# A change to a kernel

A Trainium2 kernel in Tile. Each change is traced through the code before it is run; then its result is given, and at the end why.

## The inputs

From the reference program:

~~~python
D_MODEL = 1024
BATCH = 1
SEQ = 1024
DEPTH = 1
CHUNK = 64
MIX_WIDTH = D_MODEL
M_WIDTH = MIX_WIDTH // 2
M_HEADS = 4
M_HD = M_WIDTH // M_HEADS
M_CONV = 4
R_WIDTH = MIX_WIDTH - M_WIDTH
R_HD = 64
R_HEADS = R_WIDTH // R_HD
R_DECAY_LR = 64
R_A_LR = 64
R_G_LR = 128
M_SIZES = (M_WIDTH, M_WIDTH, M_WIDTH, M_WIDTH, M_HEADS, M_HEADS)
R_SIZES = (R_WIDTH, R_WIDTH, R_WIDTH, R_DECAY_LR, R_A_LR, R_G_LR)
M_COLS = sum(M_SIZES)
R_COLS = sum(R_SIZES)
IN_COLS = M_COLS + R_COLS
X_HEADS = 4
X_HD = D_MODEL // X_HEADS
N_MEM = 256
N_EXPERTS = 32
TOP_K = 4
D_FF = D_MODEL
SWIGLU_LIMIT = 7.0
SWIGLU_ALPHA = 1.702
MOE_BLOCK = 128
LN_EPS = 1e-5
HEAD_NORM_EPS = 1e-5
RWKV_GN_EPS = 64e-5
DN_ALPHA = (2 * DEPTH) ** 0.25
DN_BETA = (8 * DEPTH) ** -0.25
kernel_name = 'hybrid_mlstm_rwkv7_moe_encoder'
~~~

The reference program's inputs, by name, type and shape:

~~~text
x: float32 [1, 1024, 1024]
mem: float32 [1, 256, 1024]
ln0_g: float32 [1024]
ln0_b: float32 [1024]
w_in: float32 [1, 1024, 3848]
m_conv_w: float32 [1, 4, 1024]
m_conv_b: float32 [1, 1024]
m_ig_b: float32 [1, 4]
m_fg_b: float32 [1, 4]
m_norm_g: float32 [1, 512]
r_mu: float32 [1, 1792]
r_w0: float32 [1, 512]
r_w2: float32 [1, 64, 512]
r_a0: float32 [1, 512]
r_a2: float32 [1, 64, 512]
r_g2: float32 [1, 128, 512]
r_kk: float32 [1, 512]
r_ka: float32 [1, 512]
r_rk: float32 [1, 512]
r_gn_g: float32 [1, 512]
r_gn_b: float32 [1, 512]
w_out: float32 [1, 1024, 1024]
ln1_g: float32 [1, 1024]
ln1_b: float32 [1, 1024]
x_wq: float32 [1, 1024, 1024]
x_wkv: float32 [1, 1024, 2048]
x_wo: float32 [1, 1024, 1024]
ln2_g: float32 [1, 1024]
ln2_b: float32 [1, 1024]
moe_wr: float32 [1, 1024, 32]
moe_br: float32 [1, 32]
moe_w1: float32 [1, 32, 1024, 2048]
moe_b1: float32 [1, 32, 2048]
moe_w2: float32 [1, 32, 1024, 1024]
moe_b2: float32 [1, 32, 1024]
ln3_g: float32 [1, 1024]
ln3_b: float32 [1, 1024]
~~~

## The kernel

This version passes the check below. Parts that the changes do not touch are left out, as marked.

~~~python
import math
from contextlib import contextmanager
import concourse.bass as bass
import concourse.tile as tile
from concourse import mybir
from concourse.masks import make_identity
F32 = mybir.dt.float32
F32R = mybir.dt.float32r
BF16 = mybir.dt.bfloat16
I32 = mybir.dt.int32
AF = mybir.ActivationFunctionType
ALU = mybir.AluOpType
AX = mybir.AxisListType
PSUM = bass.MemoryType.PSUM
DRAM = bass.MemoryType.DRAM
P = 128
S = 1024
D = 1024
NT = S // P
KT = D // P
DN_ALPHA = 2.0 ** 0.25
# ... lines 22 to 30 left out
def make_ctx(nc, tc, const, psum):
    K = Ctx()
    K.nc, K.tc, K.const = nc, tc, const
    K.ident = const.tile([P, P], F32, name="ident")
    make_identity(nc, K.ident)
    K.eps = const.tile([P, 4], F32, name="eps")
# ... lines 37 to 41 left out
class Order:
# ... lines 43 to 58 left out
    def when(self, condition):
        last = dict(self._last)
# ... lines 61 to 65 left out
    def either(self, condition, then, other):
        last = dict(self._last)
# ... lines 68 to 92 left out
    def add(self, rank, gen, delay=0.0):
# ... lines 94 to 123 left out
class Model:
# ... lines 125 to 129 left out
    def add(self, rank, gen, delay=0.0):
# ... lines 131 to 163 left out
        self.last = max(self.last, t)
    def start(self, t):
        return t[2] if t[4] is None else max(t[2], self.rings[t[4]][0])
    def run(self):
        self.order.watch = self
        while self.tasks:
# ... lines 170 to 194 left out
            else:
                wait = self.last + HOP if self.last > self.now else self.now + r[1]
# ... lines 197 to 206 left out
    K.nc.scalar.copy(out=hi, in_=src)
    K.nc.vector.tensor_tensor(out=lo, in0=src, in1=hi, op=ALU.subtract)
# ... lines 209 to 211 left out
    for row, name, n in ((R_MU, "r_mu", 14), (R_CB, "m_conv_b", 8), (R_MG, "m_norm_g", 4),
                         (R_W0, "r_w0", 4), (R_A0, "r_a0", 4), (R_KK, "r_kk", 4),
                         (R_KA, "r_ka", 4), (R_RK, "r_rk", 4), (R_GG, "r_gn_g", 4),
                         (R_GB, "r_gn_b", 4)):
# ... lines 216 to 218 left out
    ps = psum.tile([P, 512], F32, name="cc_ps", tag="tp")
    nc.tensor.transpose(out=ps[:, :N_ROWS], in_=raw, identity=K.ident[:N_ROWS, :N_ROWS])
    K.cc = K.const.tile([P, N_ROWS], F32, name="cc")
    nc.vector.tensor_copy(K.cc, ps[:, :N_ROWS])
    K.omu = K.const.tile([P, 14], F32, name="omu")
    nc.vector.tensor_scalar(out=K.omu, in0=K.cc[:, R_MU:R_MU + 14], scalar1=-1.0, scalar2=1.0,
                            op0=ALU.mult, op1=ALU.add)
    K.oka = K.const.tile([P, 4], F32, name="oka")
# ... lines 227 to 230 left out
    K.nc.sync.dma_start(out=t, in_=ap.rearrange("(o n) -> o n", o=1).broadcast_to([P, n]))
# ... lines 232 to 242 left out
def layer_norm(K, pool, out, xin, g, b, eps_col=0):
# ... lines 244 to 249 left out
    rs = pool.tile([P, 2], F32, name="ln_rs", tag="ln_rs", bufs=4)
# ... lines 251 to 256 left out
def transpose_split(K, psum, src, hT, lT, col):
    nc = K.nc
    for q in range(2):
        ps = psum.tile([P, 512], F32, name="tp", tag="tp", bufs=2)
        for j in range(4):
            k = q * 4 + j
            nc.tensor.transpose(out=ps[:, j * P:(j + 1) * P], in_=src[:, k * P:(k + 1) * P],
                                identity=K.ident)
# ... lines 265 to 267 left out
    nc.tensor.matmul(out, ah, bh, start=start, stop=False)
    nc.tensor.matmul(out, ah, bl, start=False, stop=False)
    nc.tensor.matmul(out, al, bh, start=False, stop=stop)
def rstd_steps(T, out, var, eps, eps_col):
    K, nc = T.K, T.nc
# ... lines 273 to 280 left out
def norm_rows(T, x, st=None):
# ... lines 282 to 289 left out
    rs = T.tile([P, 2], "ln_rs", 3)
# ... lines 291 to 302 left out
    def __init__(self, K, pool, w, c0, raws=3, bufs=3):
# ... lines 304 to 308 left out
        nc.scalar.copy(out=self.h, in_=raw)
        nc.vector.tensor_tensor(out=self.l, in0=raw, in1=self.h, op=ALU.subtract)
def proj_cm(K, ps, W, xh, xl, n=512, ks=range(KT)):
# ... lines 312 to 320 left out
def phase_ln0(K, A, h_d, hTh, hTl, pool, psum):
    plain, xs = K.nc, []
    K.nc = nc = Order(K.tc, plain, ("tensor", "scalar", "vector", "gpsimd"))
    nc.scalar.preload_act_table_set("natural_log_exp_and_others")
    for i in range(NT):
        xs.append(pool.tile([P, D], F32, name="xt", tag="xt", bufs=NT))
# ... lines 327 to 330 left out
    def tile_of(i):
# ... lines 332 to 337 left out
        rs = pool.tile([P, 3], F32, name="ln_rs", tag="ln_rs", bufs=NT)
# ... lines 339 to 358 left out
            ps = psum.tile([P, 512], F32, name="tp", tag="tp", bufs=2)
# ... lines 360 to 369 left out
    K.nc = plain
# ... lines 371 to 378 left out
    K.headones = const.tile([P, P], F32, name="headones")
# ... lines 380 to 382 left out
    K.fc = const.tile([P, 4, NT], F32, name="fc")
    K.mask3 = const.tile([P, 3, P], F32, name="mask3")
# ... lines 385 to 388 left out
    K.maskb = const.tile([P, 4, P], BF16, name="maskb")
# ... lines 390 to 392 left out
    K.identb = const.tile([P, P], BF16, name="identb")
    nc.vector.tensor_copy(K.identb, K.ident)
    K.bsel = const.tile([4, 4, P], F32, name="bsel")
# ... lines 396 to 398 left out
    K.ones4 = const.tile([4, P], F32, name="ones4")
    nc.gpsimd.memset(K.ones4, 1.0)
    K.bselb = const.tile([96, 4, P], BF16, name="bselb")
# ... lines 402 to 404 left out
    K.onesb = const.tile([96, P], BF16, name="onesb")
    nc.gpsimd.memset(K.onesb, 1.0)
    K.gub = const.tile([96, S], BF16, name="gub")
    K.gwb = const.tile([96, S], BF16, name="gwb")
class Mixer:
    def __init__(self, K, A, O, hTh, hTl, wpool, psum):
        self.K, self.A, self.O = K, A, O
        self.hTh, self.hTl, self.wpool, self.psum = hTh, hTl, wpool, psum
        self.w_in = A["w_in"][0]
    def tmp(self, rows=P):
# ... lines 415 to 417 left out
        ps = self.psum.tile([P, S], F32, name="pj", tag="pj")
# ... lines 419 to 425 left out
        K, A, nc, pool = self.K, self.A, self.K.nc, self.pool
# ... lines 427 to 437 left out
    def rwkv_pair(self, p):
        K, O, nc, pool, psum, tmp, proj = self.K, self.O, self.K.nc, self.pool, self.psum, self.tmp, self.proj
# ... lines 440 to 445 left out
        gT = tmp()
        for h2 in range(2):
# ... lines 448 to 461 left out
        for h2 in range(2):
# ... lines 463 to 514 left out
        for h2 in range(2):
            hs = slice(h2 * 512, (h2 + 1) * 512)
            bp = psum.tile([P, 512], F32, name="ax", tag="ax")
# ... lines 518 to 532 left out
    def gates(self):
        K, A, nc, pool, psum, tmp = self.K, self.A, self.K.nc, self.pool, self.psum, self.tmp
# ... lines 535 to 543 left out
        ps = psum.tile([P, S], F32, name="pj", tag="pj")
# ... lines 545 to 581 left out
        K.ge = K.const.tile([P, NT, 3, 4], F32, name="ge")
        for h in range(2):
            ps = psum.tile([P, 4, 96], F32, name="gps", tag="ax")
            for c in range(4):
                nc.tensor.transpose(out=ps[:, c, :], in_=G[:, (h * 4 + c) * P:(h * 4 + c + 1) * P],
                                    identity=K.ident[:96, :96])
# ... lines 588 to 595 left out
        ps = psum.tile([P, 32], F32, name="aps", tag="ax")
        nc.tensor.matmul(ps, K.ones4, abd.rearrange("p a b -> p (a b)"), start=True, stop=True)
        K.ga = K.const.tile([P, 4, NT], F32, name="ga")
        nc.vector.tensor_copy(K.ga, ps.rearrange("p (a b) -> p a b", a=4))
    def mlstm_heads(self):
        K, O, nc, pool = self.K, self.O, self.K.nc, self.pool
# ... lines 602 to 613 left out
        K, O, nc, tmp = self.K, self.O, self.K.nc, self.tmp
# ... lines 615 to 639 left out
        K, O, nc = self.K, self.O, self.K.nc
# ... lines 641 to 664 left out
    def inverse_pair(self, p, td, pool):
# ... lines 666 to 669 left out
        TT = pool.tile([P, NU, P], F32, name="TT", tag="TT", bufs=2)
# ... lines 671 to 693 left out
        nc.scalar.copy(out=Wt[32:64], in_=wps[32:64])
        nc.scalar.copy(out=Wt[96:128], in_=wps[96:128])
# ... lines 696 to 702 left out
        nc.scalar.mul(out=TT[0:32, :, 32:64], in_=xps[0:32], mul=-1.0)
        nc.scalar.mul(out=TT[64:96, :, 96:128], in_=xps[64:96], mul=-1.0)
        nc.scalar.mul(out=Tc64[32:64, :, 0:32], in_=xps[32:64], mul=-1.0)
# ... lines 706 to 724 left out
    def run(self, dr):
        K, tc = self.K, self.K.tc
        with tc.tile_pool(reuse_waits="tile", name="projr", bufs=1) as self.pool:
# ... lines 728 to 737 left out
        with tc.tile_pool(reuse_waits="tile", name="projm", bufs=1) as self.pool, tc.tile_pool(reuse_waits="tile", name="inv", bufs=1) as inv:
# ... lines 739 to 745 left out
        K.nc = plain
# ... lines 747 to 750 left out
class Chunks:
    def __init__(self, K, A, O, h_d, h1_d):
        self.K, self.A, self.O, self.h_d, self.h1_d = K, A, O, h_d, h1_d
    def run(self):
        K, A, tc = self.K, self.A, self.K.tc
        plain = K.nc
        with tc.tile_pool(reuse_waits="tile", name="che", bufs=1, side="right") as self.early, tc.tile_pool(reuse_waits="tile", name="ch", bufs=1) as pool, tc.tile_pool(reuse_waits="tile", name="chp", bufs=1, space=PSUM) as psum:
# ... lines 758 to 777 left out
        K.nc = plain
    def tile(self, shape, name, bufs, dt=F32):
        return (self.early if name in EARLY else self.pool).tile(shape, dt, name=name, tag=name, bufs=bufs)
    def bank(self, tag, bufs, shape=(P, 512)):
        return self.psum.tile(list(shape), F32, name=tag, tag=tag, bufs=bufs)
# ... lines 783 to 786 left out
    def load_r(self, c):
        B = self.r[c] = Ctx()
# ... lines 789 to 796 left out
    def load_m(self, c):
        B = self.m[c] = Ctx()
# ... lines 799 to 801 left out
        K, nc = self.K, self.nc
# ... lines 803 to 818 left out
        K, nc = self.K, self.nc
# ... lines 820 to 855 left out
    def chain(self):
        K, nc = self.K, self.nc
        heads = [(p, i, slice((2 * p + i) * 64, (2 * p + i + 1) * 64)) for p in range(4) for i in range(2)]
        self.load_t(0)
        for c in range(NT):
            yield lambda: self.prepared >= c
            B, first, Z, ar, TT = self.r[c], c == 0, self.Z, self.ar[c], self.TT[c]
# ... lines 863 to 882 left out
            yp = from_state(1)
# ... lines 884 to 896 left out
            if c < NT - 1:
# ... lines 898 to 904 left out
                if not first:
# ... lines 906 to 908 left out
            y2 = self.bank("rc", 2)
# ... lines 910 to 921 left out
    def rwkv_out(self, c, y):
        K, nc = self.K, self.nc
# ... lines 924 to 927 left out
        nc.vector.tensor_tensor(out=y, in0=y, in1=st[:, 0].unsqueeze(2).broadcast_to([P, 8, 64]), op=ALU.subtract)
# ... lines 929 to 935 left out
        nc.vector.tensor_tensor(out=y, in0=y, in1=st[:, 2].unsqueeze(2).broadcast_to([P, 8, 64]), op=ALU.mult)
        yield 0.0, 1.0
        yield "tp"
        tp = self.bank("tp", 1, (P, 4, P))
        yf = y.rearrange("p a b -> p (a b)")
        for p in range(4):
            nc.tensor.transpose(out=tp[:, p], in_=yf[:, p * P:(p + 1) * P], identity=K.ident)
        mx = self.tile([P, 4, P], "mxr", 1)
        for p in range(4):
            nc.scalar.activation(out=mx[:, p], in_=tp[:, p], func=AF.Identity, scale=K.cc[:, R_GG + p:R_GG + p + 1],
                                 bias=K.cc[:, R_GB + p:R_GB + p + 1])
# ... lines 947 to 954 left out
    def mlstm(self):
        K, nc, ge = self.K, self.nc, self.K.ge
        for c in range(NT):
            yield lambda: self.chained >= c - 2
            B, first, tcs = self.m[c], c == 0, slice(c * P, (c + 1) * P)
            yield "tp"
            va = self.tile([P, 4, 129], "va", 1)
            tp = self.bank("tp", 1, (P, 4, P))
            for h in range(4):
                nc.tensor.transpose(out=tp[:, h], in_=B.v[:, h], identity=K.ident)
            nc.gpsimd.memset(va[:, :, 128:129], 1.0)
            nc.scalar.copy(out=va[:, :, 0:128], in_=tp)
            wb = self.tile([96, 4, P], "wb", 1, BF16)
            nc.gpsimd.tensor_tensor(out=wb, in0=K.bselb, in1=K.gwb[:, tcs].unsqueeze(1).broadcast_to([96, 4, P]),
                                    op=ALU.mult)
            if c < NT - 1:
                wv = self.tile([P, 4, 129], "wv", 1)
                nc.gpsimd.tensor_tensor(out=wv, in0=va, in1=ge[:, c, 2, :].unsqueeze(2).broadcast_to([P, 4, 129]),
# ... lines 973 to 976 left out
            tp = self.bank("tp", 1, (P, 4, P))
            for h in range(4):
                nc.tensor.transpose(out=tp[:, h], in_=B.k[:, h], identity=K.ident)
            nc.scalar.copy(out=kt, in_=tp)
            yield 0.5, 0.0, 1.0
            yield "m"
            ep = self.bank("m", 2)
            flat = lambda t: t.rearrange("p a b -> p (a b)")
            nc.tensor.matmul(ep, K.gub[:, tcs], flat(K.bselb), start=True, stop=False)
            nc.tensor.matmul(ep, K.onesb, flat(wb), start=False, stop=False)
            nc.tensor.matmul(ep, K.identb, flat(K.maskb), start=False, stop=True)
# ... lines 988 to 991 left out
            sp = self.bank("m", 2)
# ... lines 993 to 999 left out
            for g in range(2):
                gs = slice(2 * g, 2 * g + 2)
                if not first:
                    yield "m"
                    o2 = self.bank("m", 2, (P, 2, 129))
# ... lines 1005 to 1011 left out
                o1 = self.bank("m", 2, (P, 2, 129))
# ... lines 1013 to 1015 left out
                if first:
                    nc.scalar.copy(out=num[:, gs], in_=o1)
# ... lines 1018 to 1020 left out
            if c < NT - 1:
                self.load_m(c + 1)
                for g in range(2):
                    yield "m"
                    dp = self.bank("m", 2, (P, 2, 129))
# ... lines 1026 to 1028 left out
                    if first:
# ... lines 1030 to 1037 left out
    def mlstm_out(self, c, num):
        K, nc = self.K, self.nc
# ... lines 1040 to 1051 left out
        rs = self.tile([P, 3, 4], "mrs", 2)
        nc.vector.tensor_tensor(out=rs[:, 2], in0=mv[:, :, 1], in1=r, op=ALU.mult)
        nc.vector.tensor_tensor(out=rs[:, 2], in0=rs[:, 2], in1=r, op=ALU.mult)
        yield 0.0, 2.0
        yield from rstd_steps(self, rs[:, 0], rs[:, 2], 1e-5, 0)
        nc.vector.tensor_tensor(out=rs[:, 0], in0=rs[:, 0], in1=r, op=ALU.mult)
        nc.vector.scalar_tensor_tensor(out=rs[:, 1], in0=mv[:, :, 0], scalar=-1.0, in1=rs[:, 0], op0=ALU.mult,
# ... lines 1059 to 1061 left out
        for h in range(4):
            nc.scalar.activation(out=hs[:, h], in_=num[:, h, 0:128], func=AF.Identity, scale=rs[:, 0, h:h + 1],
                                 bias=rs[:, 1, h:h + 1])
        yield 0.0, 1.0
        yield "tp"
        tp = self.bank("tp", 1, (P, 4, P))
        for h in range(4):
            nc.tensor.transpose(out=tp[:, h], in_=hs[:, h], identity=K.ident)
# ... lines 1070 to 1075 left out
    def project(self):
        K, nc, W = self.K, self.nc, self.W
        for c in range(NT):
            yield lambda: self.weighted and min(self.rwkv_done, self.mlstm_done) >= c and self.normed >= c - 2
            mh, ml = self.mix[c]
            rt = self.tile([P, D], "resid", 2)
            nc.sync.dma_start(out=rt, in_=self.h_d[c * P:(c + 1) * P, :])
            yield 0.0, 1.0
            for n in range(2):
                ns = slice(n * 512, (n + 1) * 512)
                op = self.bank("op", 1)
                for k in range(KT):
                    nc.tensor.matmul(op, mh[:, k], W[0][:, k, ns], start=(k == 0), stop=False)
                    nc.tensor.matmul(op, mh[:, k], W[1][:, k, ns], start=False, stop=False)
                    nc.tensor.matmul(op, ml[:, k], W[0][:, k, ns], start=False, stop=(k == KT - 1))
                    yield 0.65, 0.0
                nc.vector.scalar_tensor_tensor(out=rt[:, ns], in0=rt[:, ns], scalar=DN_ALPHA, in1=op, op0=ALU.mult,
# ... lines 1093 to 1097 left out
        K, nc = self.K, self.nc
# ... lines 1099 to 1101 left out
class Attention:
    def __init__(self, K, A, R, O, h1_d):
        self.K, self.A, self.R, self.O, self.h1_d = K, A, R, O, h1_d
    def run(self):
        K, tc, plain = self.K, self.K.tc, self.K.nc
        K.nc = self.nc = Order(tc, plain, ATTN_ORDERED)
# ... lines 1108 to 1110 left out
        with pool("wk") as wk:
            self.psum, kvt, self.pool = prep.__enter__(), kvT.__enter__(), kv.__enter__()
            self.kv = [kvt.tile([P, 2 * KT, 256], F32R, name=f"kv{i}") for i in range(2)]
            self.WK = [wk.tile([P, KT, D], F32R, name=f"WK{i}") for i in range(2)]
# ... lines 1115 to 1121 left out
            with pool("vw") as vw:
                self.VW = [vw.tile([P, KT, D], F32R, name=f"VW{i}") for i in range(2)]
# ... lines 1124 to 1130 left out
                self.keep = pool("keepr", side="right")
                self.R.setup(self.keep.__enter__())
                with pool("at") as self.pool, pool("atp", space=PSUM) as self.psum:
                    self.tiles()
        K.nc = plain
    def tile(self, shape, name, bufs, dt=F32):
        return self.pool.tile(shape, dt, name=name, tag=name, bufs=bufs)
    def bank(self, tag, bufs, shape=(P, 512)):
        return self.psum.tile(list(shape), F32, name=tag, tag=tag, bufs=bufs)
    def memory(self):
        K, nc, pool = self.K, self.nc, self.pool
        mem = []
        for i in range(2):
            mem.append(self.tile([P, KT, P], "w_raw", 3).rearrange("p k n -> p (k n)"))
# ... lines 1145 to 1147 left out
        for i in range(2):
            for q in range(2):
                yield "tp"
                ps = self.bank("tp", 3)
                for j in range(4):
                    k = q * 4 + j
                    nc.tensor.transpose(out=ps[:, j * P:(j + 1) * P], in_=mem[i][:, k * P:(k + 1) * P],
                                        identity=K.ident)
                cs = slice(i * P, i * P + P)
# ... lines 1157 to 1159 left out
        for c in range(2 * KT):
            if c + 1 < 2 * KT:
                W.append(Wcols(K, pool, self.A["x_wkv"][0], (c + 1) * P, 3, 2))
            yield "pr"
            ps = self.bank("pr", 4)[:, :256]
# ... lines 1165 to 1168 left out
    def query_weights(self, pool):
        K, nc = self.K, self.nc
        wq = self.A["x_wq"][0].rearrange("(k p) n -> p k n", p=P)
        raw = []
        def load(h):
            raw.append(pool.tile([P, KT, 256], F32, name="wq", tag="wq", bufs=2))
            nc.sync.dma_start(out=raw[h], in_=wq[:, :, h * 256:(h + 1) * 256])
        load(0)
        for h in range(4):
# ... lines 1178 to 1180 left out
            T = [pool.tile([P, 2, D], F32R, name=n, tag=n, bufs=2) for n in ("wqh", "wql")]
            for d in range(2):
                for q in range(2):
                    yield "tp"
                    ps = self.bank("tp", 3)
                    for j in range(4):
                        nc.tensor.transpose(out=ps[:, j * P:(j + 1) * P],
                                            in_=raw[h][:, q * 4 + j, d * P:(d + 1) * P], identity=K.ident)
                    qs = slice(q * 512, q * 512 + 512)
                    split(K, T[0][:, d, qs], T[1][:, d, qs], ps)
                    yield 0.5, 0.0, 1.5
            self.wqT[h] = T
            self.nT = h + 1
    def score_weights(self):
        K, nc = self.K, self.nc
        for h in range(4):
            yield lambda: self.nT > h and self.nk >= 2 * h + 2
            T = self.wqT[h]
            for c2 in range(4):
                yield "pr"
                ps = self.bank("pr", 4, (P, 2, 256))
                for j in range(2):
                    cs = slice((2 * c2 + j) * P, (2 * c2 + j + 1) * P)
                    for d in range(2):
                        kh, kl = self.kv[0][:, 2 * h + d], self.kv[1][:, 2 * h + d]
                        nc.tensor.matmul(ps[:, j], T[0][:, d, cs], kh, start=d == 0, stop=False)
                        nc.tensor.matmul(ps[:, j], T[0][:, d, cs], kl, start=False, stop=False)
                        nc.tensor.matmul(ps[:, j], T[1][:, d, cs], kh, start=False, stop=d == 1)
                hs = slice(h * 256, (h + 1) * 256)
# ... lines 1210 to 1212 left out
    def output_weights(self):
        K, nc = self.K, self.nc
        raws = []
        for r in range(KT):
            raw = self.tile([P, KT, P], "w_raw", 3).rearrange("p k n -> p (k n)")
            nc.sync.dma_start(out=raw, in_=self.A["x_wo"][0][r * P:(r + 1) * P, :])
            raws.append(raw)
# ... lines 1220 to 1230 left out
    def value_weights(self):
        K, nc = self.K, self.nc
        for h in range(4):
            ps = [self.bank("pr", 4) for i in range(4)]
            for d in range(2):
                yield lambda: self.nO >= 2 * h + d + 1
                wh, wl = self.wo[2 * h + d]
                for m in range(2):
                    vh, vl = (t[:, KT + 2 * h + d, m * P:(m + 1) * P] for t in self.kv)
                    for n in range(2):
                        ns = slice(n * 512, (n + 1) * 512)
                        o = ps[2 * m + n]
                        nc.tensor.matmul(o, vh, wh[:, ns], start=d == 0, stop=False)
                        nc.tensor.matmul(o, vh, wl[:, ns], start=False, stop=False)
                        nc.tensor.matmul(o, vl, wh[:, ns], start=False, stop=d == 1)
                        if d == 1:
                            split(K, self.VW[0][:, 2 * h + m, ns], self.VW[1][:, 2 * h + m, ns], o)
                        yield 0.65, 0.0
                self.nV = 2 * h + d + 1
    def tiles(self):
        K, A = self.K, self.A
        self.g = bcast_rows(K, self.pool, A["ln2_g"][0], D, "ln2g")
# ... lines 1253 to 1258 stand in the diff
        self.w.add(3, self.project())
        self.w.add(0, self.R.biases(self, A), 12.0)
        self.w.run()
    def load_tiles(self):
        for i in range(2):
            yield from self.load_h(i)
    def load_h(self, i):
        K, nc = self.K, self.nc
        hh, hl = self.h[i] = [self.tile([P, KT, P], n, 2, F32R) for n in ("hh", "hl")]
        for q in range(2):
            qs = slice(q * 4, q * 4 + 4)
# ... lines 1270 to 1274 left out
            tp = self.bank("tp", 2, (P, 4, P))
            for j in range(4):
                nc.tensor.transpose(out=tp[:, j], in_=raw[:, j], identity=K.ident)
# ... lines 1278 to 1280 left out
    def scores(self):
        K, nc, WK = self.K, self.nc, self.WK
        for i in range(NT):
            yield lambda: self.loaded >= i and self.projected >= i - 2
            hh, hl = self.h[i]
            sp = self.bank("sp", 1, (P, D))
            for n in range(2):
                ns = slice(n * 512, (n + 1) * 512)
                for k in range(KT):
                    nc.tensor.matmul(sp[:, ns], hh[:, k], WK[0][:, k, ns], start=(k == 0), stop=False)
                    nc.tensor.matmul(sp[:, ns], hh[:, k], WK[1][:, k, ns], start=False, stop=False)
                    nc.tensor.matmul(sp[:, ns], hl[:, k], WK[0][:, k, ns], start=False, stop=(k == KT - 1))
# ... lines 1293 to 1303 left out
            for h in range(4):
                nc.scalar.activation(out=pr[:, h], in_=s4[:, h], func=AF.Exp, scale=SCORE_SCALE,
                                     bias=st[:, 0, h:h + 1], accum_out=st[:, 1, h:h + 1])
            self.w.add(0, self.softmax(i, pr, st), 1.7)
            yield 0.0, 1.7
    def softmax(self, i, pr, st):
        K, nc = self.K, self.nc
# ... lines 1311 to 1317 left out
        for q in range(2):
            yield "tp"
            tp = self.bank("tp", 2, (P, 4, P))
            for n in range(4):
                c = q * 4 + n
                nc.tensor.transpose(out=tp[:, n], in_=pf[:, c * P:(c + 1) * P], identity=K.ident)
# ... lines 1324 to 1327 left out
    def project(self):
        K, nc, W = self.K, self.nc, self.VW
        for i in range(NT):
            yield lambda: self.scored >= i and self.done >= i - 2
            th, tl = self.p[i]
            rt, st = self.tile([P, D], "h2", 2), None
            nc.sync.dma_start(out=rt, in_=self.h1_d[i * P:(i + 1) * P, :])
            yield 0.0, 1.0
            for n in range(2):
                ns = slice(n * 512, (n + 1) * 512)
                op = self.bank("pr", 2)
                for k in range(KT):
                    nc.tensor.matmul(op, th[:, k], W[0][:, k, ns], start=(k == 0), stop=False)
                    nc.tensor.matmul(op, th[:, k], W[1][:, k, ns], start=False, stop=False)
                    nc.tensor.matmul(op, tl[:, k], W[0][:, k, ns], start=False, stop=(k == KT - 1))
                    yield 0.65, 0.0
                nc.vector.scalar_tensor_tensor(out=rt[:, ns], in0=rt[:, ns], scalar=DN_ALPHA, in1=op, op0=ALU.mult,
                                               op1=ALU.add)
                if i == NT - 1:
                    if n == 0:
                        st = self.tile([P, 2, 6], "ln_st", 3)
                    nc.vector.bn_stats(out=st[:, n, :], in_=rt[:, ns])
# ... lines 1350 to 1357 left out
NE = 32
NDUMP = 128
LIMIT = 7.0
SW_ALPHA = 1.702
class Router:
    def __init__(self, K, A, keep, h2_d, acc_d):
        nc = K.nc
        self.K, self.h2_d, self.acc_d = K, h2_d, acc_d
        self.wr = keep.tile([P, KT, NE], F32, name="wr")
        nc.sync.dma_start(out=self.wr, in_=A["moe_wr"][0].rearrange("(k p) e -> p k e", p=P))
        self.br = bcast_rows(K, keep, A["moe_br"][0], NE, "br")
        z = keep.tile([P, P], F32, name="zrow")
        nc.gpsimd.memset(z, 0.0)
        for t in (h2_d, acc_d):
            nc.sync.dma_start(out=t[S:S + NDUMP, :].rearrange("r (a n) -> r a n", a=KT),
                              in_=z.unsqueeze(1).broadcast_to([P, KT, P]))
    def setup(self, keep):
        K, nc = self.K, self.K.nc
        self.cols = keep.tile([P, NT, NE, 6], BF16, name="cols")
        iof = keep.tile([P, 2 * P], F32, name="iof")
        flat = iof.rearrange("p (a b) -> p a b", a=NT)
        nc.gpsimd.iota(flat, pattern=[[1, NT], [0, NE]], base=0, channel_multiplier=0,
                       allow_small_or_imprecise_dtypes=True)
        nc.gpsimd.tensor_copy(self.cols[:, :, :, 0], flat)
        nc.gpsimd.iota(flat, pattern=[[0, NT], [0, NE]], base=0, channel_multiplier=1,
                       allow_small_or_imprecise_dtypes=True)
        nc.gpsimd.tensor_copy(self.cols[:, :, :, 1], flat)
        nc.gpsimd.memset(self.cols[:, :, :, 2], 1.0)
        self.iota = keep.tile([P, 2 * P], BF16, name="iota")
# ... lines 1387 to 1389 left out
        self.iota4 = keep.tile([P, 4, 32], F32, name="iota4")
        nc.gpsimd.iota(self.iota4, pattern=[[0, 4], [1, 32]], base=0, channel_multiplier=0,
                       allow_small_or_imprecise_dtypes=True)
        self.tri = keep.tile([P, P], BF16, name="tri")
# ... lines 1394 to 1396 left out
        self.ones = keep.tile([P, P], BF16, name="ones")
        nc.gpsimd.memset(self.ones, 1.0)
        self.row1 = keep.tile([P, NE], F32, name="row1")
        nc.gpsimd.memset(self.row1, 1.0)
        self.dump = keep.tile([P, 1], F32, name="dump")
        nc.gpsimd.iota(self.dump, pattern=[[0, 1]], base=-S, channel_multiplier=-1,
                       allow_small_or_imprecise_dtypes=True)
        self.dump4 = keep.tile([P, 1], F32, name="dump4")
        self.quarter = keep.tile([P, 1], F32, name="quarter")
        for g in range(4):
            rs = slice(32 * g, 32 * g + 32)
            nc.gpsimd.iota(self.dump4[rs], pattern=[[0, 1]], base=-S, channel_multiplier=-1,
# ... lines 1409 to 1427 stand in the diff
                for r in range(3):
                    nc.sync.dma_start(out=raw[32 * r:32 * r + 32, :], in_=A[name][0][:, cs])
                yield 0.0, 3.0
                for r in range(3):
                    rs = slice(32 * r, 32 * r + 32)
                    nc.scalar.copy(out=part, in_=raw)
                    yield 0.0, 0.8
                    nc.vector.tensor_copy(t[rs, cs], part[rs])
# ... lines 1436 to 1438 left out
    def emit(self, T, i, h2):
        K, nc = self.K, T.nc
        rows = slice(i * P, (i + 1) * P)
        queue = nc.gpsimd if i >= NT - 2 else nc.scalar
        queue.dma_start(out=self.h2_d[rows, :], in_=h2)
        hT = T.tile([P, KT, P], "h2T", 1) if i < NT - 1 else T.tile([P, 4, 256], "prob", 1).rearrange(
            "p h (a t) -> p (h a) t", a=2)
        for q in range(2):
            yield "tp"
            tp = T.bank("tp", 2, (P, 4, P))
            for n in range(4):
                c = q * 4 + n
                nc.tensor.transpose(out=tp[:, n], in_=h2[:, c * P:(c + 1) * P], identity=K.ident)
            nc.scalar.copy(out=hT[:, q * 4:q * 4 + 4], in_=tp)
            yield 0.5, 0.0, 1.0
        yield 0.0, 0.8
        yield "lg"
        lp = T.bank("lg", 2)
        for k in range(KT):
            nc.tensor.matmul(lp[:, :NE], hT[:, k], self.wr[:, k], start=(k == 0), stop=(k == KT - 1))
        small = lambda n, w=NE: T.tile([P, w], n, 2)
        b = lambda t: t.broadcast_to([P, NE])
        lg = small("lg")
        nc.vector.tensor_tensor(out=lg, in0=lp[:, :NE], in1=self.br, op=ALU.add)
        top = small("top", 8)
        nc.vector.max(out=top, in_=lg)
        v1, v4 = top[:, 0:1], top[:, 3:4]
        gt, eq, ce, ex = small("gt"), small("eq"), small("ce"), small("ex")
        nc.vector.tensor_tensor(out=gt, in0=lg, in1=b(v4), op=ALU.is_gt)
        nc.vector.tensor_tensor(out=eq, in0=lg, in1=b(v4), op=ALU.is_equal)
        need = small("need", 2)
        nc.vector.tensor_reduce(out=need[:, 0:1], in_=gt, axis=AX.X, op=ALU.add)
        nc.vector.tensor_scalar(out=need[:, 0:1], in0=need[:, 0:1], scalar1=-1.0, scalar2=4.0, op0=ALU.mult,
                                op1=ALU.add)
        nc.vector.tensor_tensor_scan(out=ce, data0=self.row1, data1=eq, initial=0.0, op0=ALU.mult, op1=ALU.add)
        nc.vector.tensor_tensor(out=ce, in0=ce, in1=b(need[:, 0:1]), op=ALU.is_le)
        nc.vector.tensor_tensor(out=eq, in0=eq, in1=ce, op=ALU.mult)
        sel = small("sel")
        nc.vector.tensor_tensor(out=sel, in0=gt, in1=eq, op=ALU.add)
        nc.vector.tensor_copy(self.selb[:, i], sel)
# ... lines 1479 to 1487 stand in the diff
            nc.tensor.matmul(pp[:, :NE], self.ones, self.selb[:, j], start=(j == 0), stop=False)
        nc.tensor.matmul(pp[:, :NE], self.tri, self.selb[:, i], start=(i == 0), stop=True)
        if i == NT - 1:
            for j in range(NT):
                nc.tensor.matmul(pp[:, NE:2 * NE], self.ones, self.selb[:, j], start=(j == 0), stop=(j == NT - 1))
        nc.vector.scalar_tensor_tensor(out=self.pos[:, i], in0=pp[:, :NE], scalar=1.0, in1=sel, op0=ALU.add,
                                       op1=ALU.mult)
        nc.vector.tensor_scalar(out=self.pos[:, i], in0=self.pos[:, i], scalar1=-1.0, scalar2=None, op0=ALU.add)
        nc.vector.tensor_scalar(out=self.posb[:, i], in0=self.pos[:, i], scalar1=256.0, scalar2=None, op0=ALU.min)
        nc.vector.tensor_tensor(out=ex, in0=ex, in1=sel, op=ALU.mult)
# ... lines 1498 to 1503 stand in the diff
            nc.vector.tensor_copy(self.cols[:, i, :, j], ex)
        if i == NT - 1:
            nu = small("nu")
            nc.vector.tensor_scalar(out=nu, in0=pp[:, NE:2 * NE], scalar1=-128.0, scalar2=0.0, op0=ALU.add, op1=ALU.max)
            nc.vector.tensor_scalar(out=nu, in0=nu, scalar1=1.0 / 32, scalar2=31.0 / 64, op0=ALU.mult, op1=ALU.add)
            nc.vector.tensor_copy(self.units, nu)
# ... lines 1510 to 1515 stand in the diff
    def count(self, e, oh, lp):
        for i in range(NT):
            self.K.nc.tensor.matmul(lp, oh[:, i], self.cols[:, i, e], start=(i == 0), stop=(i == NT - 1))
    def slots(self, lp, dump, pool, nb):
        nc = self.K.nc
        ls = pool.tile([P, nb, 8], F32, name="ls", tag=f"ls{nb}", bufs=2)
        nc.vector.tensor_copy(ls[:, :, :6], lp[:, :6 * nb].rearrange("p (b c) -> p b c", b=nb))
# ... lines 1523 to 1541 left out
AHEAD = 4
# ... lines 1543 to 1546 left out
def phase_moe(K, A, R, h2_d, acc_d, out_d, n_exp=NE):
    nc, tc = K.nc, K.tc
    plain = nc
    K.nc = nc = order = Order(tc, nc, ORDERED)
    w1, w2 = A["moe_w1"][0], A["moe_w2"][0]
    acc4 = acc_d.rearrange("r (g n) -> (r g) n", g=4)
    with tc.tile_pool(reuse_waits="tile", name="moe", bufs=1) as pool, tc.tile_pool(reuse_waits="tile", name="moep", bufs=1, space=PSUM) as psum:
# ... lines 1554 to 1556 left out
        pos = [0]
# ... lines 1558 to 1570 left out
        def split_next():
            if pos[0] >= len(stream):
                return
            item = stream[pos[0]]
            wh = pool.tile([P, 2, 512], F32R, name="wh", tag="wh", bufs=AHEAD + 1)
            wl = pool.tile([P, 2, 512], F32R, name="wl", tag="wl", bufs=AHEAD + 1)
            nc.scalar.copy(out=wh, in_=raw[item])
            eng = nc.gpsimd if pos[0] % 24 in ON_POOL else nc.vector
# ... lines 1579 to 1588 stand in the diff
                nc.tensor.matmul(ps[:, n], st_h, wl[:, n], start=False, stop=last)
            split_next()
        def bias(ps, b, e, cols):
            for n in range(2):
                nc.tensor.matmul(ps[:, n], K.sel[:, e:e + 1].broadcast_to([96, P]), b[:, cols(n):cols(n) + 512],
                                 start=True, stop=False)
        def prep_oh(e, b):
            oh = pool.tile([P, NT, P], BF16, name="oh", tag="oneh", bufs=1)
# ... lines 1597 to 1602 left out
        def prep(e):
# ... lines 1604 to 1606 left out
            xg = pool.tile([P, D], F32, name="xg", tag="xg", bufs=1)
# ... lines 1608 to 1618 left out
        def prep_units(e):
            idx = xs[e][0]
            xg2 = pool.tile([P, D], F32, name="xg2", tag="xg2", bufs=1)
# ... lines 1622 to 1627 left out
        def prep_t(e, q):
            _, _, xg, _, xh, xl = xs[e]
            tp = psum.tile([P, 4, P], F32, name="tp", tag="tp", bufs=2)
            for n in range(4):
                c = q * 4 + n
                nc.tensor.transpose(out=tp[:, n], in_=xg[:, c * P:(c + 1) * P], identity=K.ident)
            split(K, xh[:, 4 * q:4 * q + 4], xl[:, 4 * q:4 * q + 4], tp)
        def unit_w1(e, j, hu, xT, w):
            m, n = xT.shape[2], hu.shape[2]
            b1 = K.b1.rearrange("p (a j g n) -> p a j g n", a=2, j=2, n=n)
            se = K.sel[:, e:e + 1].broadcast_to([96, m])
            for g in range(P // m):
                nc.tensor.matmul(hu[m * g:m * g + m], se, b1[:, :, j, g], start=True, stop=False,
                                 tile_position=(0, m * g))
            for k in range(KT):
                wk = w((j, k))
                for g in range(P // m):
                    nc.tensor.matmul(hu[m * g:m * g + m], xT[:, k], wk[:, :, g * n:(g + 1) * n], start=False,
                                     stop=(k == KT - 1), tile_position=(0, m * g))
        def unit_w2(e, act, m, w):
            nb, n = m // 32, 8 * m
            tp = psum.tile([P, 4, P], F32, name="tpu2", tag="tp", bufs=2)
            for j in range(2):
                for b in range(nb):
                    nc.tensor.transpose(out=tp[:, j * nb + b], in_=act[j][:, b * P:(b + 1) * P], identity=K.ident)
# ... lines 1653 to 1669 stand in the diff
                step(0, 64)
                with nc.when(nus[e] > 2):
                    nc.either(nus[e] > 3, lambda: step(64, 64), lambda: step(64, 32))
            nc.either(nus[e] > 1, pairs, lambda: step(0, 32))
        def units_w1(e, j, st):
            if j == 0:
                st["xuT"] = pool.tile([P, KT, P], F32, name="xuT", tag="xuT", bufs=1)
                for q in range(2):
                    tp = psum.tile([P, 4, P], F32, name="tpx", tag="tp", bufs=2)
                    for n in range(4):
                        k = q * 4 + n
                        nc.tensor.transpose(out=tp[:, n], in_=xs[e][3][:, k * P:(k + 1) * P], identity=K.ident)
                    nc.scalar.copy(out=st["xuT"][:, 4 * q:4 * q + 4], in_=tp)
# ... lines 1683 to 1689 left out
        def units_w2(e, st):
            def step(t, m):
                yp = unit_w2(e, [st[j][:, 4 * t:4 * t + 4 * m] for j in range(2)], m, lambda key: raw[e, key])
                n = 8 * m
                for g in range(P // m):
                    nc.vector.tensor_copy(out=y2[t:t + m, g * n:(g + 1) * n], in_=yp[m * g:m * g + m, :n])
            by_units(e, step)
        def units_rest(e, n):
            cur = {}
            def again(key):
                if key not in cur:
                    cur.clear()
                    cur[key] = load(e, key, "al")
                return cur[key]
            pm = pool.tile([P, NT], F32, name="pm", tag="pm", bufs=1)
            nc.vector.tensor_scalar(out=pm, in0=R.pos[:, :, e], scalar1=-128.0 - 32.0 * NSTAT, scalar2=None,
                                    op0=ALU.add)
            with tc.For_i(NSTAT, n, 1):
                oh = pool.tile([P, NT, P], BF16, name="oh1", tag="ah", bufs=1)
# ... lines 1709 to 1718 left out
                xu = pool.tile([P, D], F32, name="xu", tag="ysb", bufs=1)
# ... lines 1720 to 1722 left out
                for k in range(KT):
                    nc.tensor.transpose(out=tp[:, k], in_=xu[:32, k * P:(k + 1) * P], identity=K.ident[:32, :32])
                xuT = pool.tile([P, KT, 32], F32, name="xuT1", tag="xuT", bufs=1)
                nc.scalar.copy(out=xuT, in_=tp)
                act = []
                for j in range(2):
                    hu = psum.tile([P, 2, P], F32, name="hur", tag="hu", bufs=2)
                    unit_w1(e, j, hu, xuT, again)
                    act.append(pool.tile([P, 512], F32, name="gcr", tag="gcu", bufs=2)[:, :P])
                    glu(K, pool, hu, act[j], "u")
                yp = unit_w2(e, act, 32, again)
                yu = pool.tile([P, 256], F32, name="yus", tag="yus", bufs=1)
                nc.scalar.activation(out=yu, in_=yp[:, :256], func=AF.Copy, scale=rg[:, 1])
# ... lines 1736 to 1738 left out
        def scatter(y, row):
            nc.gpsimd.indirect_dma_start(out=acc_d[:, :], out_offset=bass.IndirectOffsetOnAxis(ap=row, axis=0),
# ... lines 1741 to 1747 left out
        y2 = pool.tile([P, D], F32, name="y2", tag="y2", bufs=1)
# ... lines 1749 to 1761 left out
        for e in range(n_exp):
# ... lines 1763 to 1765 left out
            ah = pool.tile([P, KT, P], F32R, name="ah", tag="ah", bufs=1)
            al = pool.tile([P, KT, P], F32R, name="al", tag="al", bufs=1)
            def act_t(j, act):
                tp = psum.tile([P, 4, P], F32, name="tp", tag="tp", bufs=2)
                for n in range(4):
                    nc.tensor.transpose(out=tp[:, n], in_=act[:, n * P:(n + 1) * P], identity=K.ident)
                split(K, ah[:, 4 * j:4 * j + 4], al[:, 4 * j:4 * j + 4], tp)
            hu = psum.tile([P, 2, 512], F32, name="hu", tag="hu", bufs=2)
            bias(hu, K.b1, e, lambda n: n * D)
            for k in range(KT):
# ... lines 1776 to 1784 left out
                product(hu, xh[:, k], xl[:, k], (e, (0, k)), k == KT - 1)
# ... lines 1786 to 1788 left out
            bias(hu, K.b1, e, lambda n: n * D + 512)
            for k in range(KT):
# ... lines 1791 to 1795 left out
                if k == LS and late:
                    late_static(*late)
                if k == KA1:
                    with nc.when(nus[e] > 0):
                        units_w1(e, 0, st)
                    if more:
                        loads(e + 1, KEYS[:8])
                product(hu, xh[:, k], xl[:, k], (e, (1, k)), k == KT - 1)
# ... lines 1804 to 1810 stand in the diff
                if k == KA2:
                    with nc.when(nus[e] > 0):
                        units_w1(e, 1, st)
                    if more:
                        loads(e + 1, KEYS[8:16])
                if k == PU and more:
# ... lines 1817 to 1823 stand in the diff
                units_w2(e, st)
            late = (e, y, idx, rg)
            if more:
                loads(e + 1, KEYS[16:])
            for key in KEYS:
                raw.pop((e, key))
        final = Final(K, A, pool, lambda n: pool.tile([P, 2, 512], F32, name="W", tag=f"W{n}",
                                                      bufs=1).rearrange("p a n -> p (a n)"), acc_d, out_d)
# ... lines 1832 to 1834 left out
        K.nc = nc = plain
# ... lines 1836 to 1841 left out
class Final:
    def __init__(self, K, A, pool, take, acc_d, out_d):
        self.K, self.acc_d, self.out_d, self.pool, self.take = K, acc_d, out_d, pool, take
        self.g, self.b = take(0), take(1)
        for t, n in ((self.g, "ln3_g"), (self.b, "ln3_b")):
            K.nc.sync.dma_start(out=t, in_=A[n][0].rearrange("(o n) -> o n", o=1).broadcast_to([P, D]))
    def run(self):
        K, plain = self.K, self.K.nc
# ... lines 1850 to 1852 left out
        for i in range(NT):
            xs.append(self.take(2 + i))
            nc.sync.dma_start(out=xs[i], in_=self.acc_d[i * P:(i + 1) * P, :])
            st.append(small[:, i * 32:i * 32 + 32])
        for i in range(NT + 1):
# ... lines 1858 to 1868 left out
            if i < NT:
# ... lines 1870 to 1876 left out
                nc.scalar.activation(out=r, in_=var, func=AF.Sqrt, bias=K.eps[:, 0:1])
# ... lines 1878 to 1891 left out
def hybrid_encoder(tc, A, out):
    nc = tc.nc
    with tc.tile_pool(reuse_waits="tile", name="const", bufs=1) as const, tc.tile_pool(name="dr", bufs=1, space=DRAM) as dr:
        K = make_ctx(nc, tc, const, None)
# ... lines 1896 to 1901 left out
        h_d = dr.tile([S, D], F32, name="d_h")
        h1_d = dr.tile([S, D], F32, name="d_h1")
        h2_d = dr.tile([S + NDUMP, D], F32, name="d_h2")
        acc_d = dr.tile([S + NDUMP, D], F32, name="d_acc")
        with tc.tile_pool(reuse_waits="tile", name="mixc", bufs=1) as mixc:
            K.const = mixc
            mixer_consts(K)
            with tc.tile_pool(reuse_waits="tile", name="hT", bufs=1) as hp, tc.tile_pool(reuse_waits="tile", name="wp", bufs=1) as wpool, \
                    tc.tile_pool(reuse_waits="tile", name="psA", bufs=2, space=PSUM) as psum:
                hTh = [hp.tile([P, KT, 512], F32R, name=f"hTh{i}") for i in range(2)]
                hTl = [hp.tile([P, KT, 512], F32R, name=f"hTl{i}") for i in range(2)]
                with tc.tile_pool(reuse_waits="tile", name="ln0", bufs=1) as pool:
# ... lines 1914 to 1918 left out
        with tc.tile_pool(reuse_waits="tile", name="keep", bufs=1) as keep:
            R = Router(K, A, keep, h2_d, acc_d)
            attention = Attention(K, A, R, O, h1_d)
            attention.run()
            phase_moe(K, A, R, h2_d, acc_d, out)
            attention.keep.__exit__(None, None, None)
_INS = ["x", "mem", "ln0_g", "ln0_b", "w_in", "m_conv_w", "m_conv_b", "m_ig_b", "m_fg_b", "m_norm_g",
        "r_mu", "r_w0", "r_w2", "r_a0", "r_a2", "r_g2", "r_kk", "r_ka", "r_rk", "r_gn_g", "r_gn_b", "w_out",
        "ln1_g", "ln1_b", "x_wq", "x_wkv", "x_wo", "ln2_g", "ln2_b", "moe_wr", "moe_br", "moe_w1", "moe_b1",
        "moe_w2", "moe_b2", "ln3_g", "ln3_b"]
def kernel(**inputs):
# ... lines 1930 to 1933 left out
    arrays, A = {}, {}
# ... lines 1935 to 1937 left out
        A[name] = nc.dram_tensor(f"in_{name}_dram", a.shape, mybir.dt.from_np(a.dtype), kind="ExternalInput").ap()
    out = nc.dram_tensor("out_0_dram", (1, S, D), F32, kind="ExternalOutput").ap()
# ... lines 1940 to 1943 left out
~~~

## The check

Each version is built for the chip and then run in the instruction-level simulator with its race detector on. The run must end, and the outputs must be finite and agree with the reference within bounds. A version can fail by a data race, a semaphore race, a deadlock, NaN or inf, wrong values, a read of memory that it has not written, or a refusal by the build. The simulator fills memory that was never written with NaN and refuses most reads of bytes that still belong to an earlier tile. Tile gives a tile its slot at its first write; tiles of one tag take their slots in the order in which the code first writes them, while other ready work may be reordered; a deadlock over slots is found when the kernel is built. The race detector takes semaphore waits and drains, with what follows from them, as order. Queue order serves between TensorE's matmuls and transposes, except in the row-tile case below; on another engine it does not order a compute instruction's write after an earlier compute instruction's read, whatever the distance. It also counts as data races, when nothing orders them, two engines on one PSUM bank and 32-partition quadrant, reads included; two matmuls from different row tiles of one tiling mode into one bank and quadrant; and two Pool instructions in which different Q7 cores both read or both write the same 16 partitions, the cores being counted from each operand's start partition. A wait on an engine's compute instruction covers its earlier compute instructions. Most reads of SBUF or PSUM bytes last written under another tensor's name are refused, padding included.

## Change 1, to the kernel above

~~~diff
--- before.py
+++ after.py
@@ -1253,6 +1253,9 @@
         self.b = bcast_rows(K, self.pool, A["ln2_b"][0], D, "ln2b")
         self.loaded = self.scored = self.projected = self.done = -1
         self.p, self.x, self.h = {}, {}, {}
+        self.b2 = self.tile([2 * NE, 512], "b2h", 1)
+        for r in range(2):
+            self.nc.sync.dma_start(out=self.b2[NE * r:NE * r + NE, :], in_=A["moe_b2"][0][:, 512 * r:512 * r + 512])
         self.w = Model(self.nc, {"tp": 2, "lg": 2})
         self.w.add(0, self.load_tiles())
         self.w.add(2, self.scores())
@@ -1409,19 +1412,18 @@
                            allow_small_or_imprecise_dtypes=True)
             nc.gpsimd.memset(self.quarter[rs], float(g))
         self.selb = keep.tile([P, NT, NE], BF16, name="selb")
-        self.pos = keep.tile([P, NT, NE], F32, name="pos")
+        self.pos = flat
         self.posb = keep.tile([P, NT, NE], BF16, name="posb")
         self.units = keep.tile([P, NE], I32, name="units")
         self.most = keep.tile([P, 1], I32, name="most")
         K.b1 = keep.tile([96, 2 * D], BF16, name="b1p")
-        K.b2 = keep.tile([96, D], BF16, name="b2p")
         K.sel = keep.tile([96, NE], BF16, name="sel")
     def biases(self, T, A):
         K, nc = self.K, T.nc
         for r in range(3):
             rs = slice(32 * r, 32 * r + 32)
             nc.vector.tensor_copy(K.sel[rs, :], K.ident[rs, rs])
-        for t, name, n in ((K.b1, "moe_b1", 2 * D), (K.b2, "moe_b2", D)):
+        for t, name, n in ((K.b1, "moe_b1", 2 * D),):
             for c in range(0, n, 512):
                 cs = slice(c, c + 512)
                 raw, part = T.tile([96, 512], "braw", 1), T.tile([96, 512], "bpart", 1, BF16)
@@ -1479,9 +1481,6 @@
         nc.vector.tensor_tensor(out=ex, in0=lg, in1=b(v1), op=ALU.subtract)
         nc.scalar.activation(out=ex, in_=ex, func=AF.Exp)
         yield 1.7, 1.9, 1.0
-        ac = T.tile([P, KT, P], "h2T", 1).rearrange("p k n -> p (k n)")
-        nc.scalar.mul(out=ac, in_=h2, mul=DN_ALPHA)
-        queue.dma_start(out=self.acc_d[rows, :], in_=ac)
         yield "lg"
         pp = T.bank("lg", 2)
         for j in range(i):
@@ -1498,6 +1497,8 @@
         nc.vector.tensor_reduce(out=need[:, 1:2], in_=ex, axis=AX.X, op=ALU.add)
         nc.vector.reciprocal(out=need[:, 1:2], in_=need[:, 1:2])
         nc.vector.tensor_tensor(out=ex, in0=ex, in1=b(need[:, 1:2]), op=ALU.mult)
+        g2 = T.tile([P, 2, NE], "g2", 1)
+        nc.gpsimd.tensor_copy(g2, ex.unsqueeze(1).broadcast_to([P, 2, NE]))
         nc.vector.tensor_copy(self.cols[:, i, :, 3], ex)
         for j in (4, 5):
             nc.vector.tensor_tensor(out=ex, in0=ex, in1=self.cols[:, i, :, j - 1], op=ALU.subtract)
@@ -1510,6 +1511,25 @@
             nc.vector.tensor_reduce(out=need[:, 0:1], in_=nu, axis=AX.X, op=ALU.max)
             nc.vector.tensor_copy(self.most, need[:, 0:1])
         yield 0.3, 2.5, 0.5
+        yield "lg"
+        tp = T.bank("lg", 2)
+        nc.tensor.transpose(out=tp[:2 * NE, :P], in_=g2.rearrange("p a e -> p (a e)"), identity=K.ident)
+        gT = T.tile([2 * NE, P], "gT", 1)
+        nc.scalar.copy(out=gT, in_=tp[:2 * NE, :P])
+        yield 0.0, 0.5
+        ac = T.tile([P, KT, P], "h2T", 1).rearrange("p k n -> p (k n)")
+        bp = []
+        for r in range(2):
+            yield "lg"
+            bp.append(T.bank("lg", 2))
+            rs = slice(NE * r, NE * r + NE)
+            nc.tensor.matmul(bp[r], gT[rs], T.b2[rs], start=True, stop=True)
+            yield 0.0, 0.0
+        for r in range(2):
+            ns = slice(r * 512, r * 512 + 512)
+            nc.vector.scalar_tensor_tensor(out=ac[:, ns], in0=h2[:, ns], scalar=DN_ALPHA, in1=bp[r], op0=ALU.mult,
+                                           op1=ALU.add)
+        queue.dma_start(out=self.acc_d[rows, :], in_=ac)
     def one_hot(self, oh, pos, iota):
         self.K.nc.vector.tensor_tensor(out=oh, in0=iota.unsqueeze(1).broadcast_to([P, NT, P]),
                                        in1=pos.unsqueeze(2).broadcast_to([P, NT, P]), op=ALU.is_equal)
@@ -1579,10 +1599,10 @@
             eng.tensor_tensor(out=wl, in0=raw[item], in1=wh, op=ALU.subtract)
             sp[item] = (wh, wl)
             pos[0] += 1
-        def product(ps, st_h, st_l, item, last=False):
+        def product(ps, st_h, st_l, item, last=False, first=False):
             wh, wl = sp.pop(item)
             for n in range(2):
-                nc.tensor.matmul(ps[:, n], st_l, wh[:, n], start=False, stop=False)
+                nc.tensor.matmul(ps[:, n], st_l, wh[:, n], start=first, stop=False)
             for n in range(2):
                 nc.tensor.matmul(ps[:, n], st_h, wh[:, n], start=False, stop=False)
             for n in range(2):
@@ -1653,17 +1673,13 @@
             aT = pool.tile([P, 4, P], F32, name="aTu", tag="aTu", bufs=1)
             nc.scalar.copy(out=aT[:, :2 * nb], in_=tp[:, :2 * nb])
             yp = psum.tile([P, 512], F32, name="yu", tag="tp", bufs=2)
-            se = K.sel[:, e:e + 1].broadcast_to([96, m])
-            for g in range(P // m):
-                nc.tensor.matmul(yp[m * g:m * g + m, :n], se, K.b2[:, g * n:(g + 1) * n], start=True,
-                                 stop=False, tile_position=(0, m * g))
             for k in range(KT):
                 j, g0, b = k // 4, k % 4 // nb, k % nb
                 st = aT[:, j * nb + b, g0 * m:g0 * m + m]
                 for g in range(P // m):
                     nc.tensor.matmul(yp[m * g:m * g + m, :n], st,
                                      w(k).rearrange("p a n -> p (a n)")[:, g * n:(g + 1) * n],
-                                     start=False, stop=(k == KT - 1), tile_position=(0, m * g))
+                                     start=(k == 0), stop=(k == KT - 1), tile_position=(0, m * g))
             return yp
         def by_units(e, step):
             def pairs():
@@ -1804,7 +1820,6 @@
             act = pool.tile([P, 512], F32, name="act", tag="gcs", bufs=1)
             glu(K, pool, hu, act, "s")
             yp = psum.tile([P, 2, 512], F32, name="y", tag="y", bufs=1)
-            bias(yp, K.b2, e, lambda n: n * 512)
             for k in range(KT):
                 if k == A1:
                     act_t(1, act)
@@ -1817,7 +1832,7 @@
                     prep_units(e + 1)
                 if k in PT and more:
                     prep_t(e + 1, PT.index(k))
-                product(yp, ah[:, k], al[:, k], (e, k), k == KT - 1)
+                product(yp, ah[:, k], al[:, k], (e, k), k == KT - 1, k == 0)
             y = pool.tile([P, D], F32, name="ysb", tag="ysb", bufs=1)
             nc.scalar.activation(out=y, in_=yp.rearrange("p a n -> p (a n)"), func=AF.Copy, scale=rg[:, 1, 0:1])
             with nc.when(nus[e] > 0):
~~~

### Trace

1. Hunks in order.
- `tiles`: adds `self.b2`, a [64, 512] F32 tile, tag "b2h", filled by two sync DMAs.
- `setup`: `self.pos` becomes `flat`, a view of `iof`. `K.b2` (96 partitions, 2048 bytes each) is dropped, and `biases` loops over `K.b1` only.
- `emit`: the old `ac` (tag "h2T", 1 buffer), its scaling and its DMA are removed. `g2` and `gT` (1 buffer each) are added, then a transpose, two matmuls in "lg" banks, and two Vector writes of `ac`.
- `product`: gains `first`.
- `unit_w2`: loses its bias matmuls, and k == 0 becomes the start.
- Static W2: loses `bias(yp, K.b2, ...)` and passes `k == 0` as `first`.

2. `self.b2`: r=0 writes partitions 0:32 with columns 0:512 of `A["moe_b2"][0]`, and r=1 writes 32:64 with columns 512:1024. The source is [32, 1024], so both slices fit. The later reads `T.b2[rs]` use rs = 0:32 and 32:64, exactly the written rows. `T` in `emit` is the object supplying `T.nc`, `T.tile` and `T.bank`. Attention has all three, and `self.w.add(0, self.R.biases(self, A), 12.0)` passes the same object. `self.b2` is set before `self.w.run()`, so the attribute exists in time.

3. Is `flat` the right shape for `pos`? `iof` has 256 columns, and a = 8 gives b = 32, so `flat` is [128, 8, 32] F32, the old shape. The earlier users are Pool iotas and copies into `cols`. Lines 1387 to 1389 are left out, but they sit in `setup`, which is fully traced before `tiles()`. The first write of `pos` is the Vector `scalar_tensor_tensor` in `emit(0)`. Tile records write-after-read on `iof`, so a semaphore covers the Pool-to-Vector order. `self.pos[:, i]` is written and then read under the same tensor, and `R.pos[:, :, e]` in the expert phase still lies in the keep pool. Eight writes, i = 0..7, fill it all. This closes.

4. Space. The keep pool loses 1024 bytes (pos) and 2048 (b2p) per partition. The attention pool gains 2048 (b2h), 256 (g2) and 512 (gT), that is 2816. Both live together, so the attention phase changes by -256 bytes, and the expert phase loses 3072.

5. Gate values. `ex` is exp(lg - v1), masked by `sel`, then multiplied by the reciprocal of the sum. `g2` is copied right after that multiply and before the in-place subtraction for j = 4. Pool reads SBUF and writes SBUF, which is legal. The Vector subtract that overwrites `ex` needs a wait on the Pool read, and Tile supplies it from the access history. `g2` is [128, 2, 32], both halves equal to the normalised gate.

6. Transpose: input [128, 64], identity 128 by 128, output `tp[:64, :128]`, F32, inside one bank. `gT` is [64, 128], and ScalarE copies all of it. Rows 0:32 and 32:64 are both gate^T. Matmul r computes gT[rs].T @ b2[rs], that is [128, 32] @ [32, 512], the gate-weighted sum of bias half r. Both operands start on the same partition (0 or 32), and 512 F32 columns fill one bank, as the Trainium skill's PSUM page allows.

7. Do the two matmuls collide as different row tiles? r=0 is row tile 0 and r=1 is row tile 32, possibly concurrent. The PSUM page says different row tiles must not share a bank and quadrant. `bp` holds two separately allocated "lg" tiles, both live until the Vector reads. With emits not interleaved the sequence over two slots is lp A, pp B, tp A, bp0 B, bp1 A, so the banks differ. If another `lp` came between bp0 and bp1, bp1 would take bp0's slot only after bp0's Vector reader finished. This closes either way.

8. Vector reads `bp[r]` from PSUM and `h2` from SBUF, one PSUM tensor input, and writes `ac` in SBUF. The result is DN_ALPHA * h2 + bias half. Each r covers 512 columns, so all 1024 are written before the DMA.

9. Slot order of tag "h2T". Before, `ac(i)` was written ahead of the `pp` step; now it is last. If the first write of hT(i+1) were traced before the write of `ac(i)`, then `ac(i)` would wait for the logit matmuls of i+1. Those need an "lg" bank, and if that bank is first written after bp0 and bp1, these hold both until `ac(i)` is written: a cycle. Can emits overlap so far? The added tail is a 64-row transpose, a copy, two short matmuls and two Vector operations, a few microseconds. The yields printed in `emit` sum to about 12 to 15 µs with it.

10. The spacing of emits: `project` costs 16 yields of 0.65, or 10.4, per tile, and `scores` has 48 matmuls of 512 columns per tile, about as much. `scores` needs `projected >= i - 2`, so tile 7's scores can only start once tile 5 is projected, and they share TensorE with project(6). The spacing from tile 5 to 6 is thus about 20 µs, above the emit length. Between tiles 6 and 7 it can drop to about 10, but hT(7) is allocated from "prob", not "h2T". Only ac(6) and then ac(7) use "h2T" there, and their order is harmless. The starting point of each emit and the queueing in `Model.run` are left out, so this rests on estimates, yet the margin is fair.

11. `h2` is now read later. `project` for tile i+2 waits on `self.done >= i - 2`, in its own index, before reusing the 2-buffer "h2" ring. Where `done` is set is left out. If it follows the emit, the late read is covered; a slot wait covers data safety regardless.

12. New yields: "lg" is followed by two-value tuples (`0.0, 0.5` and `0.0, 0.0`). How `Model.run` treats a ring with a missing third value is left out. The printed `self.now + r[1]` needs only two.

13. `product`: with k == 0, the first matmul of each n has start=True, and `ps[:, n]` is 512 F32, its own bank. The following two passes have start=False, and k = 1..7 all False with stop at k == 7. `has_written` is cleared once per bank. `hu` products keep `first=False` behind `bias`, whose start is True.

14. `unit_w2`: m = 32 gives n = 256 and four column tiles, m = 64 gives n = 512 and two. Each g has its own partitions m*g on quadrant borders, so start at k = 0 clears only its own quadrants, as the PSUM page states (bank × quadrants written). k = 1..7 accumulate. With 128-row operands every tile is row tile 0.

15. Totals. Formerly every slot added gate * (act W2 + b2); every selected token sits in one slot per selected expert, in the static block or a unit. Now gate * b2 is added once per token in `acc_d`, and the scatter adds gate * act W2. The sums agree. The order of DRAM writes of `acc_d` against the scatters remains Tile's.

16. Forecast: no fault is established. The riskiest access is the late write of `ac` in the single "h2T" slot while both "lg" banks are held. It closes on the estimated tile spacing and on `if i < NT - 1 else T.tile([P, 4, 256], "prob", 1)`. A deadlock is the main residual risk.

Verdict before the run: it passes the check (chance of passing: 80 in 100).

### Result

The version passed the check.

## Why change 1 passed

A near version failed with a data race:

~~~text
PsumBankConflict: PSUM bank conflict (core 0): PE WRITE(lg_8030) and the earlier PE WRITE(lg_8030) both use PSUM bank 7, partitions 0-31, and nothing orders them: the earlier instruction is PE instruction #4426 and engine PE is only synchronized with PE instructions through #4419. PSUM collision: two Tensor Engine matmuls from different row tiles (stationary operands at SBUF partitions 0 and 32, tiling mode 32x128) write the same PSUM bank quadrant (partitions 0-127 and 0-127) without ordering. The PE array runs different row tiles of one tiling mode concurrently; on trn2 this is NRT error 1004 (PSUM_COLLISION) at 4 or more fp32 columns per matmul and silently wrong sums at 1-2 columns.
[cut]
~~~

From that version to this one (the hunks that bear on the fault; one other is left out):

~~~diff
--- before.py
+++ after.py
@@ -1254,7 +1254,7 @@
         self.loaded = self.scored = self.projected = self.done = -1
         self.p, self.x, self.h = {}, {}, {}
-        self.b2 = self.tile([P, 256], "b2q", 1)
-        for r in range(4):
-            self.nc.sync.dma_start(out=self.b2[32 * r:32 * r + 32, :], in_=A["moe_b2"][0][:, 256 * r:256 * r + 256])
+        self.b2 = self.tile([2 * NE, 512], "b2h", 1)
+        for r in range(2):
+            self.nc.sync.dma_start(out=self.b2[NE * r:NE * r + NE, :], in_=A["moe_b2"][0][:, 512 * r:512 * r + 512])
         self.w = Model(self.nc, {"tp": 2, "lg": 2})
         self.w.add(0, self.load_tiles())
@@ -1498,6 +1498,6 @@
         nc.vector.reciprocal(out=need[:, 1:2], in_=need[:, 1:2])
         nc.vector.tensor_tensor(out=ex, in0=ex, in1=b(need[:, 1:2]), op=ALU.mult)
-        g4 = T.tile([P, 4, NE], "g4", 1)
-        nc.gpsimd.tensor_copy(g4, ex.unsqueeze(1).broadcast_to([P, 4, NE]))
+        g2 = T.tile([P, 2, NE], "g2", 1)
+        nc.gpsimd.tensor_copy(g2, ex.unsqueeze(1).broadcast_to([P, 2, NE]))
         nc.vector.tensor_copy(self.cols[:, i, :, 3], ex)
         for j in (4, 5):
@@ -1514,19 +1514,20 @@
         yield "lg"
         tp = T.bank("lg", 2)
-        nc.tensor.transpose(out=tp[:, :P], in_=g4.rearrange("p a e -> p (a e)"), identity=K.ident)
-        gT = T.tile([P, P], "gT", 1)
-        nc.scalar.copy(out=gT, in_=tp[:, :P])
+        nc.tensor.transpose(out=tp[:2 * NE, :P], in_=g2.rearrange("p a e -> p (a e)"), identity=K.ident)
+        gT = T.tile([2 * NE, P], "gT", 1)
+        nc.scalar.copy(out=gT, in_=tp[:2 * NE, :P])
         yield 0.0, 0.5
         ac = T.tile([P, KT, P], "h2T", 1).rearrange("p k n -> p (k n)")
-        for n in range(2):
+        bp = []
+        for r in range(2):
             yield "lg"
-            bp = T.bank("lg", 2)
-            for r in (2 * n, 2 * n + 1):
-                rs = slice(32 * r, 32 * r + 32)
-                nc.tensor.matmul(bp[:, 256 * (r % 2):256 * (r % 2) + 256], gT[rs], T.b2[rs], start=True, stop=True)
-            ns = slice(n * 512, n * 512 + 512)
-            nc.vector.scalar_tensor_tensor(out=ac[:, ns], in0=h2[:, ns], scalar=DN_ALPHA, in1=bp, op0=ALU.mult,
+            bp.append(T.bank("lg", 2))
+            rs = slice(NE * r, NE * r + NE)
+            nc.tensor.matmul(bp[r], gT[rs], T.b2[rs], start=True, stop=True)
+            yield 0.0, 0.0
+        for r in range(2):
+            ns = slice(r * 512, r * 512 + 512)
+            nc.vector.scalar_tensor_tensor(out=ac[:, ns], in0=h2[:, ns], scalar=DN_ALPHA, in1=bp[r], op0=ALU.mult,
                                            op1=ALU.add)
-            yield 0.0, 0.0
         queue.dma_start(out=self.acc_d[rows, :], in_=ac)
     def one_hot(self, oh, pos, iota):
~~~

The most fragile place is the pair of bias matmuls. `gT[rs]` starts at partition 0 for r=0 and at 32 for r=1, so they are different row tiles, which the PE array may run concurrently. TensorE queue order does not serve across row tiles of one tiling mode that write one bank and quadrant.

The line that keeps this right is `bp.append(T.bank("lg", 2))` inside the r loop, one PSUM tile per row tile. Both Vector reads come after both matmuls in the code, so in code order bp[0] is still unread when bp[1] is first written. The second tile therefore takes the other slot, or waits until the Vector read of bp[0] has finished. Each output is 512 fp32 columns, one whole bank.

The near version took one `bp` per pair and wrote `bp[:, 256 * (r % 2):...]` from two row tiles. Its columns were disjoint, but bank and quadrants were the same. The message names exactly that: `lg_8030`, bank 7, stationary operands at partitions 0 and 32, mode 32x128, the earlier instruction #4426, with engine PE synchronized only through #4419.

The deciding rule, that two row tiles of one tiling mode must not write one bank and quadrant unordered, stands in the Trainium skill's PSUM page and in the message, which agree. The starts added in `product` and `unit_w2` clear each bank or quadrant once, at k == 0.

On a chip. No chip run of this version is shown, and a pass in the simulator leaves that open.

The trace in hindsight. The forecast was right. Step 7 decided it: it named the two row tiles and found the separate "lg" tiles. The sums recount: 1024 + 2048 freed against 2048 + 256 + 512 = 2816 added, net -256; the printed `emit` yields total 12.2, inside the stated 12 to 15; `project` has 16 x 0.65 = 10.4. Steps 9 and 10 rest on estimated tile spacing, since `Model.run` is largely left out; the pass settles that no slot deadlock arises in this build. Step 11 rests on the unseen setting of `done`, step 12 on a guess about `r[1]`, and step 3 partly on unseen lines of `setup`; the pass settles these too, for the simulator only.

To carry over. When a change adds matmuls of one tiling mode whose operands start at different 32-partition rows, check that no two row tiles write one PSUM bank and quadrant unordered: disjoint columns of one tile are not enough, while a PSUM tile for each row tile serves if the tiles are live together or separated by a waited read.
